# A change to a kernel

A Trainium2 kernel in raw Bass. Each change is traced through the code before it is run; then its result is given, and at the end why.

## The inputs

From the reference program:

~~~python
D_MODEL = 2048
BATCH = 1
SEQ = 256
DEPTH = 1
DEC_BATCH = 8
DEC_SEQ = 1
PAST_LEN = 2048
PAGE_SIZE = 128
CONV_WIDTH = D_MODEL // 2
RET_WIDTH = D_MODEL - CONV_WIDTH
RET_HEADS = 8
RET_HEAD_DIM = RET_WIDTH // RET_HEADS
CONV_K = 3
RET_CHUNK = 128
ROPE_BASE = 10000.0
IN_WIDTH = 3 * CONV_WIDTH + 4 * RET_WIDTH
PEER_HEADS = 8
PEER_NKEYS = 128
PEER_N = PEER_NKEYS * PEER_NKEYS
PEER_QDIM = 256
PEER_HALF = PEER_QDIM // 2
PEER_TOPK = 16
PEER_TOKEN_BLOCK = 128
EPS = 1e-6
GN_EPS = 1e-5
kernel_name = "hymba_conv_retention_peer_step"
_drawn_inputs = setup_inputs
def setup_inputs(seed: int = 0) -> dict:
    key = jax.random.key(seed)
    ks = jax.random.split(key, 16)
    f32 = jnp.float32
    nrm = lambda k, s, sc: jax.random.normal(k, s, f32) * sc
    return {
        'x_prompt': nrm(ks[0], (BATCH, SEQ, D_MODEL), 1.0),
        'x_sample': nrm(ks[1], (DEC_BATCH, DEC_SEQ, D_MODEL), 1.0),
        'state_conv': nrm(ks[2], (DEPTH, DEC_BATCH, CONV_K - 1, CONV_WIDTH), 1.0),
        'state_ret': nrm(ks[3], (DEPTH, DEC_BATCH, RET_HEADS, RET_HEAD_DIM, RET_HEAD_DIM), 1.0),
        'norm_mix_g': 1.0 + nrm(ks[4], (DEPTH, D_MODEL), 0.02),
        'w_in': nrm(ks[5], (DEPTH, D_MODEL, IN_WIDTH), D_MODEL ** -0.5),
        'conv_w': nrm(ks[6], (DEPTH, CONV_K, CONV_WIDTH), CONV_K ** -0.5),
        'ret_gn_g': 1.0 + nrm(ks[7], (DEPTH, RET_WIDTH), 0.02),
        'ret_gn_b': nrm(ks[8], (DEPTH, RET_WIDTH), 0.02),
        'w_out': nrm(ks[9], (DEPTH, D_MODEL, D_MODEL), D_MODEL ** -0.5),
        'norm_ffn_g': 1.0 + nrm(ks[10], (DEPTH, D_MODEL), 0.02),
        'peer_w_q': nrm(ks[11], (DEPTH, D_MODEL, PEER_HEADS * PEER_QDIM), D_MODEL ** -0.5),
        'peer_sub_keys': nrm(ks[12], (DEPTH, PEER_HEADS, 2, PEER_NKEYS, PEER_HALF), PEER_HALF ** -0.5),
        'peer_u': nrm(ks[13], (DEPTH, PEER_N, D_MODEL), D_MODEL ** -0.5),
        'peer_v': nrm(ks[14], (DEPTH, PEER_N, D_MODEL), PEER_HEADS ** -0.5),
        'norm_final_g': 1.0 + nrm(ks[15], (D_MODEL,), 0.02),
    }
def setup_inputs(seed=0):
    import zlib
    import numpy as np
    out = dict(_drawn_inputs(seed))
    spreads = {}
    factors = {'ret_gn_g': 11.877, 'ret_gn_b': 12.096, 'norm_final_g': 20.664, 'norm_ffn_g': 12.939}
    for name, (base, spread) in spreads.items():
        noise = np.random.default_rng([zlib.crc32(name.encode()), seed]).standard_normal(out[name].shape)
        drawn = base * np.exp(spread * noise) if base else spread * noise
        out[name] = __import__('jax').numpy.asarray(drawn.astype(out[name].dtype))
    for name, factor in factors.items():
        out[name] = (out[name] * factor).astype(out[name].dtype)
    return out
~~~

## The kernel

This version passes the check below. Parts that the changes do not touch are left out, as marked.

~~~python
from contextlib import ExitStack, contextmanager
import numpy as np
import concourse.bass as bass
from concourse import mybir
F32 = mybir.dt.float32
F32R = mybir.dt.float32r
U32 = mybir.dt.uint32
BF16 = mybir.dt.bfloat16
ALU = mybir.AluOpType
ACT = mybir.ActivationFunctionType
AX = mybir.AxisListType
P = 128
D = 2048
NPROMPT, NSAMPLE = 256, 8
T = NPROMPT + NSAMPLE
CH = D // P
HEADS = 8
HD = 128
PAST = 2048
NK, TOPK = 128, 16
SETS = 2 * HEADS
PICKS = HEADS * TOPK
EPS, GN_EPS = 1e-6, 1e-5
HALF = 8
HCOLS = HALF * P
# ... lines 26 to 31 stand in the diff
SPAN = 64
GB = 8
BATCHES = T // GB
STAGED = 3
BLOCKS = BATCHES // STAGED
QUAD = 4
QUADS = SPAN // QUAD
PARTS = 3
LEAD = 7
MIXED = GROUPS - LEAD
# ... lines 42 to 47 left out
W_MAIN = W_U0 + GROUP
TILES_ROUND = 2 * GROUP
# ... lines 50 to 87 left out
CHUNK_ORDER = [HEADS * part + h for h in range(HEADS) for part in (5, 4, 3, 6)] + \
              [HEADS * part + j for j in range(HEADS) for part in (2, 1, 0)]
CONSTS = {}
def layout_consts():
    at = 0
    for name, n in (("ones", P), ("ident", P), ("iota", P), ("cosq", T), ("sinq", T), ("cosk", T), ("sink", T),
                    ("decay", HEADS * P), ("xi", HEADS * P), ("zeta", HEADS), ("gchunk", HEADS),
                    ("gone", HEADS), ("diag", NSAMPLE), ("rows", 2 * TOPK)):
        CONSTS[name] = (at, n)
        at += n
    return at
NCONST = layout_consts()
KEEP = CONSTS["cosq"][0]
def shape_constants():
    f = np.float32
    c = np.zeros((P, NCONST), f)
    def put(name, v):
        at, n = CONSTS[name]
        c[:, at:at + n] = np.broadcast_to(np.asarray(v, f), (P, n))
    put("ones", 1.0)
# ... lines 108 to 129 left out
    at, n = CONSTS["diag"]
    c[0:STACK, at:at + n] = np.tile(np.eye(NSAMPLE), (STACK // NSAMPLE, 1))
    put("rows", ROW_STARTS + [0] + ROW_LENGTHS[:-1])
    return c
class Chain:
    def __init__(self, eng, sem):
        self.eng, self.sem, self.base, self.k = eng, sem, 0, 0
    def did(self, ins):
        ins.then_inc(self.sem, 1)
        self.k += 1
    def wait(self):
        self.eng.wait_ge(self.sem, self.base + self.k)
    @contextmanager
    def fori(self, lo, hi, per):
        base, k = self.base, self.k
        with self.eng.Fori(lo, hi) as i:
            self.base, self.k = base + k + (i - lo) * per, 0
            yield i
            assert self.k == per, f"{self.k} chained instructions in the loop's body, not {per}"
        self.base, self.k = base, k + (hi - lo) * per
def build(nc, halves, xT, conv_state, ret_state, norm_mix, conv_w, gn_g, gn_b, norm_ffn, keysT, norm_fin,
          consts, out_yT, out_conv, out_pret, out_sret):
    with ExitStack() as ctx:
        def sb(name, shape, dt=F32, scope=ctx):
            return scope.enter_context(nc.sbuf_tensor(name, shape, dt))
        def sem(name):
            return ctx.enter_context(nc.semaphore(name))
        raw = sb("raw", [P, RING, HALF, P])
        whi = sb("whi", [P, RING, HALF, P], F32R)
        wlo = sb("wlo", [P, RING, HALF, P], F32R)
        xhi = sb("xhi", [P, CH, T], F32R)
        xlo = sb("xlo", [P, CH, T], F32R)
        acc = sb("acc", [P, CH, T])
        keep = sb("keep", [P, KEEP])
        gains = sb("gains", [P, 3, CH])
        stats = sb("stats", [P, 3, T])
        meansq, rstd, newton = stats[:, 0], stats[:, 1], stats[:, 2]
        total = newton
        i1T = sb("i1T", [P, T, 2], BF16)
        i2T = sb("i2T", [P, T, 2], BF16)
        gate_parts = stats[:].rearrange("p a t -> p (a t)").bitcast(BF16)\
            .rearrange("p (n t d) -> p n t d", n=PARTS, d=2)
        iota16 = sb("iota16", [P, NK], BF16)
        pair = sb("pair", [P, 2, T])
        warm = sb("warm", [P, 4])
        mix = ExitStack()
        yhi = sb("yhi", [P, 2 * HEADS, T], F32R, mix)
        ylo = sb("ylo", [P, 2 * HEADS, T], F32R, mix)
        tables = sb("tables", [P, NCONST - KEEP], F32, mix)
        vT = sb("vT", [P, T], F32, mix)
        kT = sb("kT", [P, T], F32, mix)
        qT = sb("qT", [P, T], F32, mix)
        swapped = sb("swapped", [P, T], F32, mix)
        rot = sb("rot", [P, T], F32, mix)
        v_tok = sb("v_tok", [P, 2, P], F32, mix)
        k_tok = sb("k_tok", [P, 2, P], F32, mix)
        v_parts = sb("v_parts", [P, 2, 2, NSAMPLE], F32R, mix)
        k_parts = sb("k_parts", [P, 2, 2, NSAMPLE], F32R, mix)
# ... lines 188 to 208 left out
        rx = sb("rx", [P, T], F32, mix)
        rx2 = sb("rx2", [P, T], F32, mix)
        squares = sb("squares", [P, SQ_RING, T], F32, mix)
# ... lines 212 to 226 left out
        def carver(region):
            at = [0]
            def carve(*shape):
                n = int(np.prod(shape))
                at[0] += n
                assert at[0] <= ROUTE
                names = " ".join("abcd"[:len(shape)])
                return region[:, at[0] - n:at[0]].rearrange(f"p ({names}) -> p {names}",
# ... lines 235 to 281 left out
        bank = [ctx.enter_context(nc.psum_tensor(f"bank{b}", [P, 512], F32)) for b in range(8)]
        ones, ident, iota = (keep[:, CONSTS[n][0]:sum(CONSTS[n])] for n in ("ones", "ident", "iota"))
# ... lines 284 to 294 left out
        warm_set = sem("warm_set")
# ... lines 296 to 299 left out
        sq_ready = sem("sq_ready")
        sq_used = sem("sq_used")
        sq_summed = sem("sq_summed")
        sum_done = sem("sum_done")
        ms_ready = sem("ms_ready")
        root_ready = sem("root_ready")
# ... lines 306 to 347 left out
        y_out = sem("y_out")
        stored = sem("stored")
# ... lines 350 to 381 left out
        def _(sp):
            def x_block(c):
                sp.dma_start(acc[:, 4 * c:4 * c + 4, :], xT[:, 4 * c:4 * c + 4, :]).then_inc(x_in[c], 16)
            def first_half(s):
                sp.dma_start(raw[:, s], halves[s]).then_inc(raw_full[s], 16)
            sp.dma_start(gains[:, 0, :], norm_mix).then_inc(gain_in, 16)
# ... lines 388 to 394 left out
            sp.dma_start(keep[:], consts[:, 0:KEEP]).then_inc(keep_in, 16)
            first_half(3)
            def fetch(n, at):
                for s in range(RING):
                    sp.wait_ge(lo_done, n + s - (RING - 1))
                    sp.dma_start(raw[:, s], halves[at + s]).then_inc(raw_full[s], 16)
            turns = 2 * GROUP // RING
            with sp.Fori(1, 2 * (C_LEAD + GROUP) // RING) as r:
                fetch(r * RING, r * RING)
            with sp.Fori(1, LEAD) as g:
                for i in range(turns):
                    fetch(2 * (C_LEAD + g * GROUP) + i * RING, 2 * u_tile(g) + i * RING)
            with sp.Fori(0, MIXED) as g:
                n = 2 * (C_MAIN + g * TILES_ROUND)
                for i in range(turns):
                    fetch(n + i * RING, 2 * u_tile(g + LEAD) + i * RING)
                for i in range(turns):
                    fetch(n + 2 * GROUP + i * RING, 2 * v_tile(g) + i * RING)
            with sp.Fori(MIXED, GROUPS - 1) as g:
                for i in range(turns):
                    fetch(2 * (C_TAIL + (g - MIXED) * GROUP) + i * RING, 2 * v_tile(g) + i * RING)
# ... lines 416 to 425 stand in the diff
        def _(pool):
            pool.wait_ge(x_in[3], 16)
            pool.dma_start(tables[:], consts[:, KEEP:NCONST]).then_inc(consts_in, 16)
            for i, g in ((1, norm_ffn), (2, norm_fin)):
                pool.dma_start(gains[:, i, :], g).then_inc(consts_in, 16)
            pool.dma_start(gn[:, 0, :], gn_g).then_inc(consts_in, 16)
            pool.dma_start(gn[:, 1, :], gn_b).then_inc(consts_in, 16)
            pool.dma_start(cw[:], conv_w).then_inc(consts_in, 16)
            pool.dma_start(sconv[:], conv_state).then_inc(consts_in, 16)
# ... lines 435 to 451 left out
            at, n = CONSTS["rows"]
            pool.dma_start(rows_sb.rearrange("p n a -> p (n a)"), consts[:, at:at + n]).then_inc(keys_in, 16)
# ... lines 454 to 474 left out
        def _(act):
            def hi_half(r, off):
                s = off % RING
                act.wait_ge(raw_full[s], 16 * (r + off // RING + 1))
                if not (isinstance(r, int) and RING * r + off < RING):
                    act.wait_ge(half_used, RING * r + off - (RING - 1))
                nc.scalar.copy(whi[:, s], raw[:, s]).then_inc(hi_done, 1)
            def ahead(r, k):
                hi_half(r, 2 * k + 2)
                hi_half(r, 2 * k + 3)
            def tile_done(r, k):
                act.wait_ge(half_used, RING * r + 2 * k + 2)
            def squares_of(c, n, src):
                if not (isinstance(n, int) and n < CH + 2):
# ... lines 489 to 496 stand in the diff
                nc.scalar.copy(swapped[0:64], bank[k][64:128, 0:T])
                nc.scalar.copy(swapped[64:128], bank[k][0:64, 0:T]).then_inc(swap_ready, 1)
            act.wait_ge(warm_set, 1)
            load_root(0)
            act.wait_ge(gain_in, 16)
            for c in range(CH):
                if c % 4 == 0:
                    act.wait_ge(x_in[c // 4], 16)
                nc.scalar.activation(xhi[:, c, :], acc[:, c, :], ACT.Identity, scale=gains[:, 0, c:c + 1])\
                    .then_inc(xh_ready, 1)
                if c == 3:
                    hi_half(0, 0)
                if c == 11:
                    hi_half(0, 1)
            def first_squares():
# ... lines 512 to 525 stand in the diff
                tiles, att, norm = steps_of(h)
                if first:
                    first_squares()
                elif loads_tiles(h):
                    ahead(r, 0)
                if att:
                    act.wait_ge(turned, h)
                    nc.scalar.copy(v_tok[:], bank[4][:, 0:2 * P].rearrange("p (c e) -> p c e", c=2))
                    nc.scalar.copy(vs_tok[:], bank[4][0:STACK, 2 * P:3 * P]).then_inc(tok_ready, 1)
                if norm:
                    root(h)
# ... lines 537 to 559 left out
                if att:
                    act.wait_ge(dev_ready, h)
                    nc.scalar.activation(gnorm[:], dev[:], ACT.Square).then_inc(dsq_ready, 1)
# ... lines 563 to 565 left out
                head(h)
            for h in range(HEADS, HEADS + 2):
                head(h)
            load_root(1)
            r0 = W_CONV // 2
            for k in range(BANKS, T_CONV):
                ahead(r0, k)
            r0 = W_OUT // 2
            with act.Fori(0, CH // 4) as i:
                for k in range(4):
# ... lines 576 to 582 stand in the diff
                if not isinstance(j, int) or j >= 2:
                    act.wait_ge(top_done, j - 1)
                nc.scalar.copy(sc[:, b, 0:2], bank[4 + b][:, 0:2 * NK].rearrange("p (t k) -> p t k", t=2))
                nc.scalar.copy(samp_sets[0:NSAMPLE, bass.ds(j, 1)],
                               bank[4 + b][0:NSAMPLE, 2 * NK:3 * NK].unsqueeze(1)).then_inc(sc_ready, 1)
            r0 = W_Q // 2
            act.wait_ge(keys_in, 32)
            def query_tiles(i):
                for k in range(4):
                    ahead(r0 + i * 2, k)
# ... lines 593 to 603 left out
            def gelu_out(r, k, g):
                tile_done(r, k)
                b = k % BANKS
                nc.scalar.activation(hid[:, slot_of(g, k)], bank[b][:, 0:T].unsqueeze(1), ACT.Gelu)\
# ... lines 608 to 661 left out
                rounds(g)
            for g in range(MIXED, GROUPS - 1):
                v_round(g, (g - MIXED) % 2)
            load_root(2)
            r = C_TAIL // 2 + (GROUPS - 1 - MIXED) * (GROUP // 2)
            for c in range(CH):
                if c % 2 == 0 and c // 2 < GROUP - 1:
                    ahead(r, c // 2)
                act.wait_ge(bank_free[c % BANKS],
                            FREED_TAIL + (GROUPS - 1 - MIXED) * (CH // BANKS) + c // BANKS + 1)
# ... lines 672 to 678 stand in the diff
                s = off % RING
                pe.wait_ge(lo_done, RING * r + off + 1)
                for c in range(HALF):
                    for sem_, need in (waits[c] if c in waits else ()):
                        pe.wait_ge(sem_, need)
                    nc.tensor.matmul(out, whi[:, s, c], mh[c], start=start and c == 0, stop=False)
                    nc.tensor.matmul(out, whi[:, s, c], ml[c], start=False, stop=False)
                    mm = nc.tensor.matmul(out, wlo[:, s, c], mh[c], start=False, stop=stop and c == HALF - 1)
                mm.then_inc(half_used, 1)
            def out_free(o4, off):
                if o4 is None or isinstance(o4, int) and BANKS * o4 + off < BANKS:
                    return
                pe.wait_ge(bank_free[off % BANKS], o4 + off // BANKS)
            def tile(r, k, o4, off, hi_, lo_, waits=({}, {}), between=None):
                out_free(o4, off)
                b = bank[off % BANKS][:, 0:T]
                half(r, 2 * k, b, [hi_[:, c, :] for c in range(HALF)], [lo_[:, c, :] for c in range(HALF)],
                     True, False, waits[0])
                if between:
                    between()
                half(r, 2 * k + 1, b, [hi_[:, HALF + c, :] for c in range(HALF)],
                     [lo_[:, HALF + c, :] for c in range(HALF)], False, True, waits[1])
# ... lines 701 to 710 stand in the diff
            def stacked(parts):
                return parts[:].rearrange("p a b s -> p (a b s)").bitcast(F32)
            def turn(p):
                pe.wait_ge(bank_free[0], p + 1)
                pe.wait_ge(rot_ready, 2 * p + 2)
                for t in range(2):
                    nc.tensor.transpose(bank[4][:, t * P:(t + 1) * P], vT[:, t * P:(t + 1) * P], ident)
                pe.wait_ge(v_parts_ready, p + 1)
                nc.tensor.transpose(bank[4][0:STACK, 2 * P:3 * P], stacked(v_parts), ident)
                for t in range(2):
                    nc.tensor.transpose(bank[5][:, t * P:(t + 1) * P], kT[:, t * P:(t + 1) * P], ident)
                pe.wait_ge(k_parts_ready, p + 1)
                nc.tensor.transpose(bank[5][0:STACK, 2 * P:3 * P], stacked(k_parts), ident)
                for t in range(2):
                    mm = nc.tensor.matmul(bank[6][:, t * P:(t + 1) * P], kT[:, t * P:(t + 1) * P],
                                          qT[:, t * P:(t + 1) * P], start=True, stop=True)
# ... lines 727 to 733 stand in the diff
                    nc.tensor.matmul(bank[7][:, t * P:(t + 1) * P], k_tok[:, t], v_tok[:, t], start=True, stop=True)
                for t in range(2):
                    mm = nc.tensor.matmul(bank[4 + t][:], ks_tok[:], v_diag[:, 4 * t:4 * t + 4, :],
                                          start=True, stop=True)
                mm.then_inc(st_done, 1)
            def outputs(p):
                pe.wait_ge(s1_ready, p + 1)
                nc.tensor.matmul(bank[6][:, 0:P], v_tok[:, 0], scored[:, 0], start=True, stop=True)
                nc.tensor.matmul(bank[6][:, P:2 * P], v_tok[:, 1], scored[:, 1], start=True, stop=False)
                nc.tensor.matmul(bank[6][:, P:2 * P], state1[:], qx[:], start=False, stop=True)
                pe.wait_ge(snew_ready, p + 1)
                for b in range(NSAMPLE):
                    mm = nc.tensor.matmul(bank[6][:, NPROMPT + b:NPROMPT + b + 1], s_new[:, b],
                                          qT[:, NPROMPT + b:NPROMPT + b + 1], start=True, stop=True)
                mm.then_inc(o_done, 1)
            def mean(p):
                pe.wait_ge(o_ready, p + 1)
                nc.tensor.matmul(bank[7][:, 0:T], ones, oT[:], start=True, stop=True).then_inc(mean_done, 1)
            def variance(p):
                pe.wait_ge(dsq_ready, p + 1)
                nc.tensor.matmul(bank[7][:, 0:T], ones, gnorm[:], start=True, stop=True).then_inc(var_done, 1)
            def head(h):
                r, first = h * 2, isinstance(h, int) and h == 0
                tiles, att, _ = steps_of(h)
                for k, part in enumerate((turn, states, outputs, mean)):
                    if att:
                        part(h - 1)
# ... lines 761 to 774 left out
            def out_tiles(i):
                first = isinstance(i, int) and i == 0
                for k in range(4):
                    w = ({}, {})
                    if first and k == 0:
                        w = tuple({c: [(y_ready, y_turn(s * HALF + c) + 1)] for c in range(HALF)} for s in range(2))
# ... lines 781 to 787 left out
            def score(j, b):
# ... lines 789 to 791 left out
                for t, (t0, n) in enumerate(TOK):
                    mm = nc.tensor.matmul(bank[4 + b][0:n, t * NK:(t + 1) * NK], qs[:, b, t0:t0 + n],
                                          keys_sb[:, j, :], start=True, stop=True)
                mm.then_inc(sc_done, 1)
            def query_tiles(i):
                first = isinstance(i, int) and i == 0
                for k in range(4):
# ... lines 799 to 805 left out
                    half(r, 2 * k, b, [xhi[:, c, :] for c in range(HALF)], [xlo[:, c, :] for c in range(HALF)],
# ... lines 807 to 811 left out
                    half(r, 2 * k + 1, b, [xhi[:, HALF + c, :] for c in range(HALF)],
                         [xlo[:, HALF + c, :] for c in range(HALF)], False, True, w[1])
# ... lines 814 to 817 left out
            def batch(n, e):
# ... lines 819 to 821 left out
                for t in range(GB):
                    o = bank[4 + e][:, t * SPAN:(t + 1) * SPAN]
                    for part in range(PARTS):
                        mm = nc.tensor.matmul(o, onehot2[:, e, t], gated1[:, e, part, t],
                                              start=part == 0, stop=part == PARTS - 1)
                mm.then_inc(gb_used, 1)
            for k in range(GROUP):
                if k < BANKS:
                    pe.wait_ge(q_ready, SETS - BANKS + k + 1)
                    b = bank[k][:, 0:T]
                    for s in range(2):
                        half(C_LEAD // 2, 2 * k + s, b, [xhi[:, s * HALF + c, :] for c in range(HALF)],
                             [xlo[:, s * HALF + c, :] for c in range(HALF)], s == 0, s == 1)
# ... lines 835 to 844 left out
            for b, src in ((4, pick1), (5, pick2), (6, pgate)):
                for t, (t0, n) in enumerate(TOK):
                    flat = src[:, t].rearrange("p h k -> p (h k)")
                    mm = nc.tensor.transpose(bank[b][:, t0:t0 + n], flat[0:n], ident[0:n, 0:n])
            mm.then_inc(picks_turned, 1)
# ... lines 850 to 853 left out
            def v_tiles(r, k0, o4, off0, g, buf, hook):
                w_hi, w_lo = expanded(buf)
                for k in range(GROUP):
                    for s in range(2):
                        off = off0 + 2 * k + s
                        out_free(o4, off)
                        w = {0: [(w_ready, (g + 1) * GROUP)]} if k == 0 and s == 0 else {}
                        half(r, 2 * (k0 + k) + s, bank[off % BANKS][:, 0:T], [w_hi[:, c] for c in range(GROUP)],
# ... lines 862 to 874 left out
                v_tiles(C_TAIL // 2 + (g - MIXED) * (GROUP // 2), 0, FREED_TAIL + (g - MIXED) * (CH // BANKS), 0, g, buf,
                        lambda k: None)
            for g in range(MIXED):
                rounds(g)
            for g in range(MIXED, GROUPS):
                v_round(g, (g - MIXED) % 2)
            sum_over_partitions(3)
        @block.vector
        def _(dve):
            v = nc.vector
            ch = Chain(dve, dve_step)
            v.memset(warm[:, 0:1], 1.0).then_inc(warm_set, 1)
            def lo_half(r, off):
                s = off % RING
                dve.wait_ge(hi_done, RING * r + off + 1)
                v.tensor_tensor(wlo[:, s], raw[:, s], whi[:, s].bitcast(F32), ALU.subtract).then_inc(lo_done, 1)
            def ahead(r, k):
                lo_half(r, 2 * k + 2)
                lo_half(r, 2 * k + 3)
            def tile_done(r, k):
                dve.wait_ge(half_used, RING * r + 2 * k + 2)
            def mean_square(scale, eps, src, need):
# ... lines 897 to 911 stand in the diff
                    if i or b:
                        dve.wait_ge(norm_ready, i * (CH // 2) + b)
                    for c in range(2):
                        last = v.scalar_tensor_tensor(out=pair[:, c], in0=acc[:, 2 * b + c, :],
                                                      scalar=gains[:, i, 2 * b + c:2 * b + c + 1],
                                                      in1=rstd, op0=ALU.mult, op1=ALU.mult)
                    ch.did(last)
                    ch.wait()
                    ch.did(v.tensor_copy(xhi[:, 2 * b:2 * b + 2, :], pair[:]))
                    ch.wait()
                    v.tensor_tensor(xlo[:, 2 * b:2 * b + 2, :], pair[:], xhi[:, 2 * b:2 * b + 2, :].bitcast(F32),
                                    ALU.subtract).then_inc(norm_ready, 1)
            for c in range(CH):
                dve.wait_ge(xh_ready, c + 1)
                ins = v.scalar_tensor_tensor(out=xlo[:, c, :], in0=acc[:, c, :], scalar=gains[:, 0, c:c + 1],
                                             in1=xhi[:, c, :].bitcast(F32), op0=ALU.mult, op1=ALU.subtract)
                if c % 2:
                    ins.then_inc(norm_ready, 1)
                if c == 3:
                    lo_half(0, 0)
                if c == 11:
                    lo_half(0, 1)
# ... lines 934 to 953 stand in the diff
                ch.did(v.tensor_tensor(four, four, rx[:].unsqueeze(1).to_broadcast([P, 4, T]), ALU.mult))
                ch.wait()
            def rotate(dst, b, cos, sin, n):
                dve.wait_ge(swap_ready, n + 1)
                if not (isinstance(n, int) and n == 0):
                    dve.wait_ge(rot_ready, n)
                v.tensor_tensor(dst[:], bank[b][:, 0:T], table(cos), ALU.mult).then_inc(bank_free[b], 1)
                ch.did(v.tensor_tensor(rot[:], swapped[:], table(sin), ALU.mult))
                ch.wait()
                v.tensor_tensor(dst[:], dst[:], rot[:], ALU.add).then_inc(rot_ready, 1)
            def of_head(name, p, n=1):
                return table(name)[:, bass.ds(p * n, n)]
            def attention_in(p):
                dve.wait_ge(turned, p + 1)
                v.tensor_scalar(k_tok[:], bank[5][:, 0:2 * P].rearrange("p (c e) -> p c e", c=2),
                                of_head("zeta", p), None, ALU.mult)
                v.tensor_copy(ks_tok[:], bank[5][0:STACK, 2 * P:3 * P])
                v.tensor_tensor(scored[:], bank[6][:, 0:2 * P].rearrange("p (c e) -> p c e", c=2),
                                of_head("decay", p, P).unsqueeze(1).to_broadcast([P, 2, P]), ALU.mult)
                v.tensor_tensor(qx[:], qT[:, P:2 * P], of_head("xi", p, P), ALU.mult)
                dve.wait_ge(tok_ready, p + 1)
                v.tensor_tensor(v_diag[:], vs_tok[:].unsqueeze(1).to_broadcast([STACK, NSAMPLE, P]),
                                table("diag")[0:STACK].unsqueeze(2).to_broadcast([STACK, NSAMPLE, P]),
                                ALU.mult).then_inc(att_ready, 1)
            def new_states(p):
# ... lines 979 to 982 left out
                v.scalar_tensor_tensor(out=state2[:], in0=state1[:], scalar=of_head("gchunk", p),
                                       in1=bank[7][:, P:2 * P], op0=ALU.mult, op1=ALU.add)
                dve.wait_ge(s_in, (p + 1) * 16)
                for t in range(2):
                    last = v.scalar_tensor_tensor(
                        out=s_new[:, 4 * t:4 * t + 4, :], in0=s_old[:, 4 * t:4 * t + 4, :],
                        scalar=of_head("gone", p), in1=bank[4 + t][:].rearrange("p (b e) -> p b e", b=4),
                        op0=ALU.mult, op1=ALU.add)
                last.then_inc(snew_ready, 1)
            def deviation(p):
                dve.wait_ge(o_ready, p + 1)
                dve.wait_ge(mean_done, p + 1)
                v.scalar_tensor_tensor(out=dev[:], in0=bank[7][:, 0:T], scalar=-1.0 / HD, in1=oT[:],
                                       op0=ALU.mult, op1=ALU.add).then_inc(dev_ready, 1)
            def normed(p):
                reciprocal_root(p + 2)
                if not (isinstance(p, int) and p == 0):
                    dve.wait_ge(y_ready, y_turn(p) if isinstance(p, int) else p)
                ch.did(v.tensor_tensor(yv[:], dev[:], rstd, ALU.mult))
                ch.wait()
                ch.did(v.tensor_scalar(yv[:], yv[:], gn[:, 0, bass.ds(p, 1)], gn[:, 1, bass.ds(p, 1)],
                                       ALU.mult, ALU.add))
                ch.wait()
                dve.wait_ge(silu_done, p + 1)
                ch.did(v.tensor_tensor(yv[:], yv[:], silu[:], ALU.mult))
                split_y(p)
            def parts_of(x, hi, lo, ready):
                twice = x[:, NPROMPT:T].unsqueeze(1).to_broadcast([P, 2, NSAMPLE])
                ch.did(v.tensor_copy(hi, twice))
                ch.wait()
                v.tensor_tensor(lo, twice, hi.bitcast(F32), ALU.subtract).then_inc(ready, 1)
            def values_out(h):
                tile_done(h * 2, 0)
                v.tensor_tensor(vT[:], bank[0][:, 0:T], rx[:], ALU.mult).then_inc(bank_free[0], 1)
                dve.wait_ge(bank_free[0], h + 1)
                parts_of(vT, v_parts[:, :, 0], v_parts[:, :, 1], v_parts_ready)
            def gates_out(p):
                dve.wait_ge(half_used, RING * (p * 2) + 2 * BANKS)
                v.tensor_tensor(silu[:], bank[3][:, 0:T], rx[:], ALU.mult).then_inc(bank_free[3], 1)
            def head(h):
# ... lines 1023 to 1029 left out
                if norm:
                    mean_square(1.0 / HD, GN_EPS, bank[7][:, 0:T], [(var_done, h - 1)])
# ... lines 1032 to 1054 left out
                if tiles:
                    tile_done(r, 2)
                    rotate(qT, 2, "cosq", "sinq", h * 2 + 1)
                    if first:
                        ahead(r, 3)
                        ch.did(v.tensor_tensor(rx2[:], rx[:], rx[:], ALU.mult))
                if att:
                    deviation(h - 1)
            def split_y(c):
                ch.wait()
                ch.did(v.tensor_copy(yhi[:, bass.ds(c, 1), :], yv[:].unsqueeze(1)))
                ch.wait()
                v.tensor_tensor(ylo[:, bass.ds(c, 1), :], yv[:].unsqueeze(1),
# ... lines 1068 to 1074 stand in the diff
                    ahead(W_CONV // 2, k)
            def channel(c):
                r, o4, j = W_CONV // 2, W_CONV // BANKS, c
                sel = bass.ds(c, 1)
                conv_ahead(3 * j)
                dve.wait_ge(y_ready, y_turn(HEADS + c))
                ch.did(v.tensor_copy(us[:, 0:2, :], sconv[:, sel].rearrange("p c a b -> p (c a) b")))
                conv_ahead(3 * j + 1)
                bh, bc, bb = ((3 * j + n) % BANKS for n in range(3))
                tile_done(r, 3 * j)
                v.tensor_tensor(hcs[:], bank[bh][:, 0:T], rx2[:], ALU.mult).then_inc(bank_free[bh], 1)
                tile_done(r, 3 * j + 1)
                dve.wait_ge(bank_free[bh], o4 + (3 * j) // BANKS + 1)
                ch.did(v.tensor_tensor(us[:, 2, :], bank[bc][:, NPROMPT:T], hcs[:, NPROMPT:T], ALU.mult))
                v.tensor_tensor(up[:, 2:], bank[bc][:, 0:NPROMPT], hcs[:, 0:NPROMPT], ALU.mult)\
                    .then_inc(bank_free[bc], 1)
                dve.wait_ge(bank_free[bc], o4 + (3 * j + 1) // BANKS + 1)
                ch.wait()
# ... lines 1093 to 1096 left out
                v.tensor_scalar(yv[:, 0:NPROMPT], up[:, 0:NPROMPT], taps[0], None, ALU.mult)
                ch.did(v.tensor_scalar(yv[:, NPROMPT:], us[:, 0, :], taps[0], None, ALU.mult))
                for n in range(1, 3):
                    ch.wait()
                    v.scalar_tensor_tensor(out=yv[:, 0:NPROMPT], in0=up[:, n:n + NPROMPT], scalar=taps[n],
                                           in1=yv[:, 0:NPROMPT], op0=ALU.mult, op1=ALU.add)
                    ch.did(v.scalar_tensor_tensor(out=yv[:, NPROMPT:], in0=us[:, n, :], scalar=taps[n],
                                                  in1=yv[:, NPROMPT:], op0=ALU.mult, op1=ALU.add))
                conv_ahead(3 * j + 2)
                tile_done(r, 3 * j + 2)
                ch.wait()
                v.tensor_tensor(yv[:], yv[:], bank[bb][:, 0:T], ALU.mult).then_inc(bank_free[bb], 1)
                dve.wait_ge(bank_free[bb], o4 + (3 * j + 2) // BANKS + 1)
                ch.did(v.tensor_tensor(yv[:], yv[:], rx[:], ALU.mult))
# ... lines 1111 to 1114 left out
            mean_square(1.0 / HD, GN_EPS, bank[7][:, 0:T], [(var_done, HEADS)])
# ... lines 1116 to 1119 left out
            def out_tiles(i):
                for k in range(4):
                    r = W_OUT // 2 + i * 2
                    ahead(r, k)
                    tile_done(r, k)
                    c = acc[:, bass.ds(i * 4 + k, 1), :]
                    v.tensor_tensor(c, bank[k][:, 0:T].unsqueeze(1), c, ALU.add).then_inc(x1_ready, 1)
                    if not isinstance(i, int):
                        add_square(k + 3, CH + i * 4 + k - 1, pair[:, (k + 3) % 2])
                    elif k:
                        add_square(k - 1, CH + k - 1, pair[:, (k - 1) % 2])
            out_tiles(0)
# ... lines 1132 to 1139 stand in the diff
                v.memset(idle, 0.0)
            paced = [2 * C_LEAD + 2]
            def pace():
                n = paced[0]
                if n < 2 * (C_LEAD + BATCH_AT - 1) + 2:
                    lo_half(n // RING, n % RING)
                    paced[0] = n + 1
            def no_step():
                pass
            def top16(vals, idx, src, tmp, step=no_step):
# ... lines 1150 to 1167 left out
            def top_set(j, b, k, step=no_step):
# ... lines 1169 to 1171 left out
                ch.wait()
# ... lines 1173 to 1193 left out
            with ch.fori(1, SETS // 4, 4 * 3 + 1) as i:
# ... lines 1195 to 1198 left out
            ch.wait()
            pace()
            def sums(out, lists, middle):
                first, second = lists
                at = 0
                for a0, na, nb in RECTS:
                    shape = middle + [na, nb]
                    k = len(middle)
                    place = (slice(None),) * k
                    o = out[place + (slice(at, at + na * nb),)]
                    o = o.rearrange("p (a b) -> p a b", a=na) if k == 1 else o.rearrange("p h (a b) -> p h a b", a=na)
                    last = v.tensor_tensor(o, first[place + (slice(a0, a0 + na),)].unsqueeze(k + 1).to_broadcast(shape),
                                           second[place + (slice(0, nb),)].unsqueeze(k).to_broadcast(shape), ALU.add)
                    at += na * nb
                return last
            def compare(n, m, with_, op):
                shape = [n, m * TOPK, TOPK // 2, 2]
                return v.tensor_tensor(marks[0:n, 0:m * TOPK * TOPK].rearrange("p (q a d) -> p q a d", a=TOPK // 2, d=2),
                                       twin[0:n, 0:m * TOPK].unsqueeze(2).to_broadcast(shape),
                                       with_[0:n].rearrange("p (a d) -> p a d", d=2).unsqueeze(1).to_broadcast(shape),
                                       op)
            def marked_sum(out, n, m, values, step):
                def view(x):
                    return x[0:n, 0:m * TOPK * TOPK].rearrange("p (m k a) -> p m k a", k=TOPK, a=TOPK)
                ch.did(v.tensor_tensor(view(marked), view(marks), values.to_broadcast([n, m, TOPK, TOPK]), ALU.mult))
                step()
                ch.wait()
                ch.did(v.tensor_reduce(out, view(marked), AX.X, ALU.add))
                ch.wait()
            def decode(n, m, places, ids1, ids2, out1, out2, step=no_step):
                def lists(x):
                    return x[0:n, 0:m * TOPK].rearrange("p (m a) -> p m a", a=TOPK)
                def pairs(x):
                    return x.rearrange("p m k -> p (m k)").unsqueeze(2).to_broadcast([n, m * TOPK, 2])
# ... lines 1233 to 1236 left out
                ch.wait()
                ch.did(compare(n, m, rows16[:, 0], ALU.is_ge))
                ch.wait()
                marked_sum(out1, n, m, lists(keys1).unsqueeze(2), step)
                marked_sum(row_of[0:n, 0:m], n, m, rows16[0:n, 1].unsqueeze(1).unsqueeze(1), step)
                step()
                ch.did(v.tensor_tensor(twin[0:n, 0:m * TOPK], pairs(places), pairs(row_of[0:n, 0:m]), ALU.subtract))
                ch.wait()
                ch.did(compare(n, m, iota16[:, 0:TOPK], ALU.is_equal))
                ch.wait()
                marked_sum(out2, n, m, lists(keys2).unsqueeze(2), step)
# ... lines 1248 to 1253 left out
            def route(h):
                sel = slice(h, h + 1)
                ch.wait()
                ch.did(v.tensor_copy(cand1.unsqueeze(2), cand[:, :, sel]))
# ... lines 1258 to 1260 left out
                ch.wait()
                v.tensor_copy(pickv[:, 0:2, sel], pval.unsqueeze(2))
                ch.did(v.tensor_copy(places[:, :, sel], ppos.unsqueeze(2)))
# ... lines 1264 to 1272 left out
            ch.wait()
# ... lines 1274 to 1279 left out
            ch.wait()
            ch.did(v.tensor_copy(pkplaces[0:n, 0], pkpos[0:n]))
            ch.wait()
# ... lines 1283 to 1289 left out
            ch.wait()
            dve.wait_ge(unpacked_in, 16 * HEADS)
            for n, t in ROWS:
                nt = t.stop - t.start
                last = v.tensor_tensor(pshift[0:n, t], pickv[0:n, t],
                                       pickv[0:n, t, :, 0:1].to_broadcast([n, nt, HEADS, TOPK]), ALU.subtract)
# ... lines 1296 to 1307 left out
            for n, t in ROWS:
                last = v.tensor_reduce(ptotal[0:n, t], pexp[0:n, t], AX.X, ALU.add)
            ch.did(last)
            ch.wait()
# ... lines 1312 to 1314 left out
            ch.wait()
            for n, t in ROWS:
                nt = t.stop - t.start
                last = v.tensor_tensor(pgate[0:n, t], pexp[0:n, t],
                                       precip[0:n, t].unsqueeze(3).to_broadcast([n, nt, HEADS, TOPK]), ALU.mult)
# ... lines 1320 to 1323 left out
            def twice(x):
                return x.unsqueeze(2).to_broadcast([P, T, 2])
# ... lines 1326 to 1328 left out
            ch.wait()
            ch.did(v.tensor_tensor(gate_rest[:, 0], bank[6][:, 0:T], gate_parts[:, 0, :, 0], ALU.subtract))
            ch.wait()
            ch.did(v.tensor_copy(gate_parts[:, 1], twice(gate_rest[:, 0])))
            ch.wait()
            ch.did(v.tensor_tensor(gate_parts[:, 2], twice(gate_rest[:, 0]), gate_parts[:, 1], ALU.subtract))
            ch.wait()
            def batch_in(n):
# ... lines 1337 to 1341 left out
                def equal(out, ids, picks, k):
                    shape = [P, GB, k // 2, 2]
                    return v.tensor_tensor(out.rearrange("p t (a d) -> p t a d", d=2),
                                           ids.rearrange("p (a d) -> p a d", d=2).unsqueeze(1).to_broadcast(shape),
                                           picks[:, tokens_of(b)].unsqueeze(2).to_broadcast(shape), ALU.is_equal)
                ch.did(equal(onehot1[:], iota16[:, half * SPAN:(half + 1) * SPAN], i1T, SPAN))
                equal(onehot2[:, e], iota16[:], i2T, P)
                ch.wait()
                shape = [P, GB, SPAN // 2, 2]
                for part in range(PARTS):
                    last = v.tensor_tensor(gated1[:, e, part].rearrange("p t (a d) -> p t a d", d=2),
                                           onehot1[:].rearrange("p t (a d) -> p t a d", d=2),
                                           gate_parts[:, part, tokens_of(b)].unsqueeze(2).to_broadcast(shape),
                                           ALU.mult)
# ... lines 1356 to 1365 left out
            def weigh(g, j, buf):
                if j < QUAD:
                    for k in (2 * j, 2 * j + 1):
# ... lines 1369 to 1374 left out
                        v.tensor_tensor(one, one, here[:, k // QUAD, :, k % QUAD], ALU.mult).then_inc(gt_ready, 1)
# ... lines 1376 to 1381 left out
            def add_out(r, k, off, j):
                dve.wait_ge(half_used, RING * r + 2 * k + j % 2 + 1)
                v.tensor_tensor(acc[:, j, :], bank[off % BANKS][:, 0:T], acc[:, j, :], ALU.add)\
                    .then_inc(bank_free[off % BANKS], 1)
# ... lines 1386 to 1417 left out
            for g in range(MIXED):
                rounds(g)
            for g in range(MIXED, GROUPS - 1):
                v_round(g, (g - MIXED) % 2)
            r = C_TAIL // 2 + (GROUPS - 1 - MIXED) * (GROUP // 2)
            for k in range(GROUP):
                if k < GROUP - 1:
                    ahead(r, k)
                for j in (2 * k, 2 * k + 1):
# ... lines 1427 to 1439 stand in the diff
    from concourse.bass_utils import run_bass_kernel_spmd
    a = np.asarray
    f = np.float32
    def tiles_of(w, order):
        n_in, n_out = w.shape
        return w.reshape(n_in // P, P, n_out // P, P)[order].transpose(2, 1, 0, 3)
    win = tiles_of(a(w_in)[0], np.arange(CH))
    wout = tiles_of(a(w_out)[0], np.r_[HEADS:2 * HEADS, 0:HEADS])
    wq = tiles_of(a(peer_w_q)[0], np.arange(CH))
    u = a(peer_u)[0].reshape(NK, P, CH, P).transpose(0, 3, 2, 1)
    vv = a(peer_v)[0].reshape(GROUPS, GROUP, P, GROUP, 2, P).transpose(0, 3, 2, 4, 1, 5)
    halves = np.empty((2 * TILES, P, HALF, P), f)
    def put(tile, block):
        n = block.shape[0]
        halves[2 * tile:2 * (tile + n)].reshape(n, 2, P, HALF, P)[:] = \
            block.reshape(n, P, 2, HALF, P).transpose(0, 2, 1, 3, 4)
# ... lines 1456 to 1459 left out
    for g in range(GROUPS):
        at = W_MAIN + g * TILES_ROUND
        if g < GROUPS - 1:
            put(at, u[(g + 1) * GROUP:(g + 2) * GROUP])
            at += GROUP
        put(at, vv[g].reshape(GROUP, P, 2 * GROUP, P))
# ... lines 1466 to 1489 left out
    y = r["yT"].transpose(2, 1, 0).reshape(T, D)
# ... lines 1491 to 1495 left out
~~~

## The check

Each version is built for the chip and then run in the instruction-level simulator with its race detector on. The run must end, and the outputs must be finite and agree with the reference within bounds. A version can fail by a data race, a semaphore race, a deadlock, NaN or inf, wrong values, a read of memory that it has not written, or a refusal by the build. The simulator fills memory that was never written with NaN and refuses most reads of bytes that still belong to an earlier tile.

## Change 1, to the kernel above

~~~diff
--- before.py
+++ after.py
@@ -26,6 +26,7 @@
 RING = 4
 BANKS = 4
 SQ_RING = 4
+FINAL = ((0, 4), (4, 4), (8, 4), (12, 2), (14, 1), (15, 1))
 STACK = 4 * NSAMPLE
 GROUP = 8
 GROUPS = NK // GROUP
@@ -416,10 +417,10 @@
             g = GROUPS - 1
             for i in range(turns):
                 fetch(2 * (C_TAIL + (g - MIXED) * GROUP) + i * RING, 2 * v_tile(g) + i * RING)
-            for b in range(CH // 2):
+            for b, (c, n) in enumerate(FINAL):
                 sp.wait_ge(y_out, b + 1)
-                sp.dma_start(out_yT[:, 2 * b:2 * b + 2, :], acc[:, 2 * b:2 * b + 2, :]).then_inc(stored, 16)
-            sp.wait_ge(stored, CH // 2 * 16)
+                sp.dma_start(out_yT[:, c:c + n, :], acc[:, c:c + n, :]).then_inc(stored, 16)
+            sp.wait_ge(stored, len(FINAL) * 16)
             sp.wait_ge(conv_stored, 16)
             sp.wait_ge(st_stored, 32 * HEADS)
         @block.gpsimd
@@ -489,8 +490,12 @@
                     act.wait_ge(sq_used, n - 1)
                 nc.scalar.activation(pair[:, c % 2], src, ACT.Square).then_inc(sq_ready, 1)
             def root(n):
-                act.wait_ge(ms_ready, n)
+                act.wait_ge(ms_ready, n - 1)
                 nc.scalar.activation(rstd, meansq, ACT.Abs_reciprocal_sqrt).then_inc(root_ready, 1)
+            def root_of_sum(n):
+                act.wait_ge(sum_done, n)
+                nc.scalar.activation(rstd, bank[7][:, 0:T], ACT.Abs_reciprocal_sqrt, scale=1.0 / D)\
+                    .then_inc(root_ready, 1)
             def load_root(n):
                 nc.scalar.activation(warm[:, n + 1:n + 2], warm[:, 0:1], ACT.Abs_reciprocal_sqrt)
             def swap(k):
@@ -512,14 +517,16 @@
                 hi_half(0, 2)
                 hi_half(0, 3)
                 for c in range(CH):
-                    if c >= SQ_RING:
+                    if c >= SQ_RING + 2:
                         act.wait_ge(sq_used, c - SQ_RING + 1)
-                    nc.scalar.activation(squares[:, c % SQ_RING], acc[:, c, :], ACT.Square).then_inc(sq_ready, 1)
+                    place = squares[:, c % SQ_RING] if c > 1 else pair[:, c]
+                    nc.scalar.activation(place, acc[:, c, :], ACT.Square).then_inc(sq_ready, 1)
                     if c == HALF - 1:
                         hi_half(0, 4)
-                for off in (5, 6, 7):
+                for off in (5, 6):
                     hi_half(0, off)
-                root(1)
+                root_of_sum(1)
+                hi_half(0, 7)
                 ahead(0, 3)
             def head(h):
                 r, first = h * 2, isinstance(h, int) and h == 0
@@ -576,7 +583,7 @@
                     ahead(r0 + i * 2, k)
                     act.wait_ge(x1_ready, i * 4 + k + 1)
                     squares_of(k, CH + i * 4 + k, acc[:, i * 4 + k, :])
-            root(HEADS + 2)
+            root_of_sum(2)
             samp_sets = samp.rearrange("p h c k -> p (h c) k")
             def scores_out(j, b):
                 act.wait_ge(sc_done, j + 1)
@@ -672,7 +679,7 @@
                 squares_of(c, 2 * CH + c, acc[:, c, :])
                 nc.scalar.activation(acc[:, c, :], acc[:, c, :], ACT.Identity, scale=gains[:, 2, c:c + 1])\
                     .then_inc(y_scaled, 1)
-            root(HEADS + 3)
+            root_of_sum(3)
         @block.tensor
         def _(pe):
             def half(r, off, out, mh, ml, start, stop, waits=()):
@@ -701,10 +708,13 @@
             def sum_over_partitions(n):
                 if n == 1:
                     pe.wait_ge(keep_in, 16)
-                    pe.wait_ge(sq_used, CH)
-                else:
-                    pe.wait_ge(sq_used, n * CH)
-                nc.tensor.matmul(bank[7][:, 0:T], ones, total, start=True, stop=True).then_inc(sum_done, 1)
+                pe.wait_ge(sq_used, n * CH - (n == 3))
+                parts = {1: (pair[:, 0], pair[:, 1]), 2: (total,), 3: (total, pair[:, 1])}[n]
+                for i, part in enumerate(parts):
+                    if n == 3 and i:
+                        pe.wait_ge(sq_ready, 3 * CH)
+                    mm = nc.tensor.matmul(bank[7][:, 0:T], ones, part, start=i == 0, stop=i == len(parts) - 1)
+                mm.then_inc(sum_done, 1)
             def norm_waits(base):
                 return tuple({c: [(norm_ready, base + (s * HALF + c) // 2 + 1)] for c in range(0, HALF, 2)}
                              for s in range(2))
@@ -727,7 +737,7 @@
                 mm.then_inc(turned, 1)
             def states(p):
                 if not (isinstance(p, int) and p == 0):
-                    pe.wait_ge(ms_ready, p + 1)
+                    pe.wait_ge(ms_ready, p)
                 pe.wait_ge(tok_ready, p + 1)
                 pe.wait_ge(att_ready, p + 1)
                 for t in range(2):
@@ -897,15 +907,13 @@
                 for s_, n_ in need:
                     dve.wait_ge(s_, n_)
                 v.tensor_scalar(meansq, src, scale, eps, ALU.mult, ALU.add).then_inc(ms_ready, 1)
-            def reciprocal_root(n, out=rstd):
+            def reciprocal_root(n, out=rstd, mean=meansq, scale=1.0):
                 dve.wait_ge(root_ready, n)
-                ch.did(v.tensor_tensor(newton, rstd, rstd, ALU.mult))
-                ch.wait()
-                ch.did(v.tensor_tensor(newton, newton, meansq, ALU.mult))
-                ch.wait()
-                ch.did(v.tensor_scalar(newton, newton, -0.5, 1.5, ALU.mult, ALU.add))
-                ch.wait()
-                ch.did(v.tensor_tensor(out, rstd, newton, ALU.mult))
+                ch.did(v.scalar_tensor_tensor(out=newton, in0=rstd, scalar=-0.5 * scale, in1=mean, op0=ALU.mult, op1=ALU.mult))
+                ch.wait()
+                ch.did(v.tensor_tensor(newton, newton, rstd, ALU.mult))
+                ch.wait()
+                ch.did(v.scalar_tensor_tensor(out=out, in0=newton, scalar=1.5, in1=rstd, op0=ALU.add, op1=ALU.mult))
                 ch.wait()
             def normalise(i):
                 for b in range(CH // 2):
@@ -934,20 +942,27 @@
             def add_square(c, n, of):
                 dve.wait_ge(sq_ready, n + 1)
                 if c == 0:
-                    v.tensor_copy(total, of).then_inc(sq_used, 1)
+                    v.tensor_scalar(total, of, EPS * D / P, None, ALU.add).then_inc(sq_used, 1)
                 else:
                     dve.wait_ge(sq_used, n)
                     v.tensor_tensor(total, total, of, ALU.add).then_inc(sq_used, 1)
             def first_norm():
-                for c in range(CH):
-                    add_square(c, c, squares[:, c % SQ_RING])
-                    if c == HALF - 1:
+                for c in range(2, CH, 2):
+                    dve.wait_ge(sq_ready, c + 2)
+                    if c > 2:
+                        dve.wait_ge(sq_used, c)
+                    two = squares[:, c % SQ_RING:c % SQ_RING + 2]
+                    if c == 2:
+                        v.scalar_tensor_tensor(out=pair[:], in0=pair[:], scalar=EPS * D / P / 2, in1=two,
+                                               op0=ALU.add, op1=ALU.add).then_inc(sq_used, 4)
+                    else:
+                        v.tensor_tensor(pair[:], pair[:], two, ALU.add).then_inc(sq_used, 2)
+                    if c == HALF - 2:
                         lo_half(0, 4)
                 lo_half(0, 5)
                 lo_half(0, 6)
-                mean_square(1.0 / D, EPS, bank[7][:, 0:T], [(sum_done, 1)])
+                reciprocal_root(1, rx[:], bank[7][:, 0:T], 1.0 / D)
                 lo_half(0, 7)
-                reciprocal_root(1, rx[:])
                 dve.wait_ge(consts_in, 16 * CONST_LOADS)
                 at = CONSTS["cosq"][0] - KEEP
                 four = tables[:, at:at + 4 * T].rearrange("p (n t) -> p n t", n=4)
@@ -1068,7 +1083,7 @@
                                 yhi[:, bass.ds(c, 1), :].bitcast(F32), ALU.subtract).then_inc(y_ready, 1)
             for h in range(2):
                 head(h)
-            with ch.fori(2, HEADS, 12) as h:
+            with ch.fori(2, HEADS, 11) as h:
                 head(h)
             def conv_ahead(k):
                 if k > BANKS:
@@ -1132,8 +1147,7 @@
             with dve.Fori(1, CH // 4) as i:
                 out_tiles(i)
             add_square(CH - 1, 2 * CH - 1, pair[:, 1])
-            mean_square(1.0 / D, EPS, bank[7][:, 0:T], [(sum_done, 2)])
-            reciprocal_root(HEADS + 2)
+            reciprocal_root(HEADS + 2, rstd, bank[7][:, 0:T], 1.0 / D)
             normalise(1)
             def hold():
                 ch.wait()
@@ -1427,13 +1441,11 @@
                     add_out(r, k, j, j)
                     if j:
                         add_square(j - 1, 2 * CH + j - 1, pair[:, (j - 1) % 2])
-            add_square(CH - 1, 3 * CH - 1, pair[:, 1])
-            mean_square(1.0 / D, EPS, bank[7][:, 0:T], [(sum_done, 3)])
-            reciprocal_root(HEADS + 3)
+            reciprocal_root(HEADS + 3, rstd, bank[7][:, 0:T], 1.0 / D)
             dve.wait_ge(y_scaled, CH)
-            for b in range(CH // 2):
-                two = acc[:, 2 * b:2 * b + 2, :]
-                v.tensor_tensor(two, two, rstd.unsqueeze(1).to_broadcast([P, 2, T]), ALU.mult).then_inc(y_out, 1)
+            for c, n in FINAL:
+                part = acc[:, c:c + n, :]
+                v.tensor_tensor(part, part, rstd.unsqueeze(1).to_broadcast([P, n, T]), ALU.mult).then_inc(y_out, 1)
 def kernel(x_prompt, x_sample, state_conv, state_ret, norm_mix_g, w_in, conv_w, ret_gn_g, ret_gn_b, w_out,
            norm_ffn_g, peer_w_q, peer_sub_keys, peer_u, peer_v, norm_final_g):
     import concourse.bacc as bacc
~~~

### Trace

1. Hunks in diff order.
 - `FINAL`: six (start, count) pairs over the 16 chunks of `acc`.
 - SP: output DMAs follow `FINAL`; semaphores `y_out` and `stored`.
 - ACT: `root` waits `ms_ready` one lower. The new `root_of_sum` reads `bank[7]` and writes `rstd`.
 - ACT `first_squares`: squares 0 and 1 go to `pair`, the rest to the `squares` ring. `hi_half(0, 7)` moves behind the root.
 - ACT: two more `root` calls become `root_of_sum(2)` and `root_of_sum(3)`.
 - PE: `sum_over_partitions` uses one or two matmuls into bank 7. `states` waits `ms_ready` one lower.
 - DVE: `reciprocal_root` has three chained steps and a `mean` operand. `add_square` adds EPS at c == 0. `first_norm` accumulates two chunks at a time in `pair`. `fori` count goes 12 to 11. Three `mean_square` calls and the last `add_square` go. The final multiply follows `FINAL`.

2. `FINAL`: 0–3, 4–7, 8–11, 12–13, 14, 15 give 4+4+4+2+1+1 = 16 chunks, each once. DVE increments `y_out` six times; SP waits 1 to 6 and then `stored` 96 = 6·16, a total over all six DMAs, so no partial count is trusted. The shapes `[P, n, T]` match the slices, n = 1 included.

3. Ring in the first norm. ACT c = 0, 1 write `pair[:, 0]` and `pair[:, 1]`; c = 2..5 write slots 2, 3, 0, 1, all first uses without a wait. DVE at c = 2 waits `sq_ready` 4, adds slots 2:4 into `pair`, and increments `sq_used` by 4. At c = 4 it waits `sq_ready` 6 and `sq_used` 4, reads slots 0:2, and reaches 6. ACT c = 6 waits 3, met only by 4, and rewrites slot 2, already read. ACT c = 8 waits 5, met only by 6, and rewrites slot 0, read at c = 4. Last trip: c = 14 waits `sq_ready` 16 and `sq_used` 14, and reaches 16. ACT c = 15 waits 12 for slot 3, read at c = 10 when the count became 12. Every slot is safe, and from c = 4 on the wait on `sq_used` orders each in-place read of `pair` behind its last write.

4. Is an increment of 4 or 2 on a Vector instruction legal? The Trainium skill's constraints list DMA semaphores at 16 and compute semaphores at 1. It names no encoding limit, while the `then_inc(sem, n)` call takes a count. No printed line refuses it. This remains a small open risk. The values themselves are unambiguous because only DVE increments `sq_used`.

5. EPS arithmetic. First norm: `EPS * D / P / 2` is added to both halves of `pair` on 128 partitions, so the ones matmul over both halves yields sum + EPS·D. With `scale=1.0 / D` that is mean + EPS. Later norms: `EPS * D / P` in `total` once, over 128 partitions, gives the same. The c == 0 call starts both later sums, so both receive it.

6. Newton. Step one: rstd·(−0.5·scale)·mean. Step two: times rstd. Step three: (newton + 1.5)·rstd. This equals rstd·(1.5 − 0.5·m·rstd²), the old formula. The first step has one PSUM tensor input, `bank[7]`, beside SBUF `rstd`, within the one-PSUM-input rule. Each step is followed by `ch.wait()`. There are three `did` calls against four, so a loop body with one `normed` drops from 12 to 11, as the diff has it.

7. `ms_ready` counts. The first `mean_square` is gone, so head 2 produces 1 and the last group norm produces 8. ACT `root(h)` waits h − 1: head 2 waits 1, head 9 waits 8. PE `states(p)` in head p + 1 formerly waited p + 1, now p: p = 1 waits 1, from head 2; p = 7 waits 7, from head 8. That still puts the variance read of bank 7 before the write of new states. `root_ready`: 1 from the first sum, 8 from heads, then 10 and 11, matching `HEADS + 2` and `HEADS + 3`.

8. Bank 7 now has a later DVE reader. Can PE write it meanwhile? For the first sum, `states(0)` has no `ms_ready` wait, but it has `pe.wait_ge(att_ready, p + 1)`, raised by DVE in `attention_in`, after `reciprocal_root(1)` ended in `ch.wait()`. For the second, query tiles need `norm_ready` from `normalise(1)`, behind the same chain, and scores need their results. After the third nothing follows on PE. ACT and DVE reads do not overlap each other: DVE waits `root_ready`, raised by the ACT read. All pairs are ordered.

9. Third sum. Squares 0 to 14 are added in the loop through `add_square(j - 1, ...)`, giving `sq_used` 32 + 15 = 47 = `n * CH - (n == 3)`. The second operand `pair[:, 1]` holds square 15, and PE waits `sq_ready` 48 before reading it. Square 13's copy in that half was consumed first, by ACT's wait `sq_used` 46. The two matmuls are one group, start on the first and stop on the second, and `sum_done` is raised on the last. Values are complete.

10. Aliases of `stats`. `total` is `newton`; step one overwrites it only after `root_ready`, which follows `sum_done`, so PE has finished reading. `gate_parts` covers `rstd`: ACT writes `rstd` in the third norm after `sum_done`, which follows `sq_used` 47 from DVE, later in DVE's strict FIFO than the gate reads. In the second norm the same path through `sq_used` 32 lies behind `normed`. `meansq` is read only after a group-norm `mean_square` wrote it.

11. Reuse of `pair` after the first norm. ACT squares 16 and 17 rewrite it without a `sq_used` wait, because n < 18. ACT itself waited `sum_done` 1 in `root_of_sum(1)`, and that follows both PE reads and the DVE accumulation. Ordered.

12. Deadlock at the start. After c == 6 DVE runs `lo_half(0, 4)`, which needs `hi_done` 5. ACT issues that after square 7, whose wait is 4, already met. ACT then does halves 5 and 6 and waits `sum_done` 1 before half 7. Does PE need half 7 before the sum? Its exact place is left out, but the old DVE code waited `sum_done` before `lo_half(0, 7)`, so the sum precedes PE's use of that half. DVE now waits `root_ready` there, which ACT raises before half 7. No cycle forms. At the end, PE's sum needs nothing from the removed DVE add.

13. Weighing. The counts, EPS terms, PSUM ownership and aliasing all close. The riskiest new access is the DVE read of `bank[7]` in `reciprocal_root(1)`, closed by `pe.wait_ge(att_ready, p + 1)` before the next write. What remains is the multi-count increment and any left-out use of the changed counts. The forecast is a pass.

Verdict before the run: it passes the check (chance of passing: 84 in 100).

### Result

The version passed the check.

## Why change 1 passed

A near version failed with a data race:

~~~text
PsumBankConflict: PSUM bank conflict (core 0): DVE READ(bank7) and the earlier Activation READ(bank7) both use PSUM bank 7, partitions 0-31, and nothing orders them: the earlier instruction is Activation instruction #41 and engine DVE is only synchronized with Activation instructions through #40.
Prior Instruction I-1025 : ACT Activation wait:S[sum_done]>=1 out=[dt.float32@stats_set+264:[[792, 128], [1, 264]]] in=[dt.float32@bank7_set:[[512, 128], [1, 264]], dt.float32@eps_set:[[1, 128], [1, 1]], 0.00048828125, 0] func=ActivationFunctionType.Abs_reciprocal_sqrt  update:S[root_ready]++1
[cut]
~~~

From that version to this one (the hunks that bear on the fault; 5 others are left out):

~~~diff
--- before.py
+++ after.py
@@ -492,9 +491,9 @@
                 nc.scalar.activation(pair[:, c % 2], src, ACT.Square).then_inc(sq_ready, 1)
             def root(n):
-                act.wait_ge(ms_ready, n)
+                act.wait_ge(ms_ready, n - 1)
                 nc.scalar.activation(rstd, meansq, ACT.Abs_reciprocal_sqrt).then_inc(root_ready, 1)
             def root_of_sum(n):
                 act.wait_ge(sum_done, n)
-                nc.scalar.activation(rstd, bank[7][:, 0:T], ACT.Abs_reciprocal_sqrt, bias=eps[:], scale=1.0 / D)\
+                nc.scalar.activation(rstd, bank[7][:, 0:T], ACT.Abs_reciprocal_sqrt, scale=1.0 / D)\
                     .then_inc(root_ready, 1)
             def load_root(n):
@@ -910,7 +908,7 @@
                     dve.wait_ge(s_, n_)
                 v.tensor_scalar(meansq, src, scale, eps, ALU.mult, ALU.add).then_inc(ms_ready, 1)
-            def reciprocal_root(n, out=rstd):
+            def reciprocal_root(n, out=rstd, mean=meansq, scale=1.0):
                 dve.wait_ge(root_ready, n)
-                ch.did(v.scalar_tensor_tensor(out=newton, in0=rstd, scalar=-0.5, in1=meansq, op0=ALU.mult, op1=ALU.mult))
+                ch.did(v.scalar_tensor_tensor(out=newton, in0=rstd, scalar=-0.5 * scale, in1=mean, op0=ALU.mult, op1=ALU.mult))
                 ch.wait()
                 ch.did(v.tensor_tensor(newton, newton, rstd, ALU.mult))
@@ -954,12 +952,15 @@
                     if c > 2:
                         dve.wait_ge(sq_used, c)
-                    at = c % SQ_RING
-                    v.tensor_tensor(pair[:], pair[:], squares[:, at:at + 2], ALU.add).then_inc(sq_used, 2 if c > 2 else 4)
+                    two = squares[:, c % SQ_RING:c % SQ_RING + 2]
+                    if c == 2:
+                        v.scalar_tensor_tensor(out=pair[:], in0=pair[:], scalar=EPS * D / P / 2, in1=two,
+                                               op0=ALU.add, op1=ALU.add).then_inc(sq_used, 4)
+                    else:
+                        v.tensor_tensor(pair[:], pair[:], two, ALU.add).then_inc(sq_used, 2)
                     if c == HALF - 2:
                         lo_half(0, 4)
                 lo_half(0, 5)
                 lo_half(0, 6)
-                mean_square(1.0 / D, EPS, bank[7][:, 0:T], [(sum_done, 1)])
-                reciprocal_root(1, rx[:])
+                reciprocal_root(1, rx[:], bank[7][:, 0:T], 1.0 / D)
                 lo_half(0, 7)
                 dve.wait_ge(consts_in, 16 * CONST_LOADS)
@@ -1147,6 +1148,5 @@
                 out_tiles(i)
             add_square(CH - 1, 2 * CH - 1, pair[:, 1])
-            mean_square(1.0 / D, EPS, bank[7][:, 0:T], [(sum_done, 2)])
-            reciprocal_root(HEADS + 2)
+            reciprocal_root(HEADS + 2, rstd, bank[7][:, 0:T], 1.0 / D)
             normalise(1)
             def hold():
@@ -1442,6 +1442,5 @@
                     if j:
                         add_square(j - 1, 2 * CH + j - 1, pair[:, (j - 1) % 2])
-            mean_square(1.0 / D, EPS, bank[7][:, 0:T], [(sum_done, 3)])
-            reciprocal_root(HEADS + 3)
+            reciprocal_root(HEADS + 3, rstd, bank[7][:, 0:T], 1.0 / D)
             dve.wait_ge(y_scaled, CH)
             for c, n in FINAL:
~~~

The change makes ScalarE and VectorE both read `bank[7]` for the same sum, and that pair could most easily have broken. ACT reads it in `root_of_sum` after `act.wait_ge(sum_done, n)` and raises `root_ready` on that read. DVE reads that sum only as `mean` in `reciprocal_root`, after `dve.wait_ge(root_ready, n)`. The reads are therefore ordered.

The near version had the same ACT read, but also kept `mean_square(1.0 / D, EPS, bank[7][:, 0:T], [(sum_done, 1)])`. That DVE read waited on `sum_done` alone, so both engines were released by the same increment. The message shows it: the earlier instruction is I-1025, waiting `S[sum_done]>=1` and updating `root_ready`, and DVE is synchronized only through Activation #40, not #41. The DVE instruction is not printed; by the printed lines it is this `mean_square`, the only DVE read of that sum, since `reciprocal_root` there took `meansq` and waited `root_ready`.

The deciding rule is the Trainium skill's PSUM page: two engines must not access one bank and quadrant at once, reads against reads included. The message enforces the same. This version removes the three sum-related `mean_square` calls and passes `bank[7]` to `reciprocal_root`. In the kernel before the change, ACT read `meansq` from SBUF, so DVE alone read the bank there.

On a chip. No chip run of this version is shown, and a pass in the simulator leaves that open.

The trace in hindsight. The forecast was right. Step 8 decided it: "DVE waits `root_ready`, raised by the ACT read" is exactly the order that the near version lacked. Step 13 named the DVE read of `bank[7]` as the riskiest access, but weighed it only against the later write, closed by `att_ready`, while the near version's failure points at the ACT read.

Step 11 is false in one detail: squares 16 and 17 are issued inside `with act.Fori(0, CH // 4) as i:`, so `n` is not a Python int, the test `isinstance(n, int) and n < CH + 2` fails, and `act.wait_ge(sq_used, n - 1)` is issued for 15 and 16. Its conclusion stands, since `sq_used` had reached 16 before `sum_done` 1. Recounted: `sq_used` goes 4, 6, ... 16; the third sum waits 47; `ms_ready` runs 1 to 8; the EPS terms sum to EPS·D.

Step 4's doubt about increments of 4 and 2 is settled for the build and simulator only. Step 12 leaned partly on where PE uses half 7, which is left out, and step 8 on left-out score and query lines; the pass shows neither deadlock nor conflict there.

To carry over. When a change lets a second engine read a PSUM bank directly, check that the two reads are ordered, as here by a wait on a semaphore raised by the other engine's read, since the matmul's own semaphore releases both readers at once.
